# A change to a kernel

A Trainium2 kernel in raw Bass. Each change is traced through the code before it is run; then its result is given, and at the end why.

## The inputs

From the reference program:

~~~python
D_MODEL = 1024
BATCH = 1
SEQ = 1024
DEPTH = 2
N_MIXERS = 2
EPS = 1e-6
A_EXPAND = 2
A_WIDTH = A_EXPAND * D_MODEL
A_CHUNK = 128
A_HEADS = 16
A_HEAD_DIM = A_WIDTH // A_HEADS
B_GROUPS = ((128, 1), (512, 4), (2048, 16))
B_N_GROUPS = len(B_GROUPS)
B_HEADS = 16
B_HEAD_DIM = 64
B_WIDTH = B_HEADS * B_HEAD_DIM
B_QKV = B_N_GROUPS * 3 * B_WIDTH
B_TOTAL_HEADS = B_N_GROUPS * B_HEADS
REL_BUCKETS = 32
REL_EXACT = 8
REL_MAX_DISTANCE = 1024
N_A_LAYERS = (DEPTH + 1) // 2
N_B_LAYERS = DEPTH // 2
NEG_INF = -1e30
DEPTH_2 = 1
N_META = 16
CHUNK = 128
PAD = CHUNK - N_META
HEAD_DIM = 64
SB_HEADS = 4
SB_W = SB_HEADS * HEAD_DIM
SSD_HEADS = 8
SSD_W = SSD_HEADS * HEAD_DIM
SSD_GROUPS = 2
SSD_STATE = 128
SSD_CONV = 4
SSD_CONV_DIM = SSD_W + 2 * SSD_GROUPS * SSD_STATE
HG_HEADS = 4
HG_DK = 64
HG_DV = 64
HG_W = HG_HEADS * HG_DV
D_MIX = SB_W + SSD_W + HG_W
D_FF = 4 * D_MODEL
TINY = 1e-30
_first_inputs = second_inputs
_narrow_inputs = second_inputs
def setup_inputs(seed=0):
    out = dict(first_inputs(seed))
    for name, value in second_inputs(seed + 1).items():
        if name != "x":
            out[name + "_2"] = value
    return out
def setup_inputs(seed=0):
    import zlib
    import numpy as np
    out = dict(_drawn_inputs(seed))
    spreads = {}
    factors = {'ssd_D_2': 29.437}
    for name, (base, spread) in spreads.items():
        noise = np.random.default_rng([zlib.crc32(name.encode()), seed]).standard_normal(out[name].shape)
        drawn = base * np.exp(spread * noise) if base else spread * noise
        out[name] = jnp.asarray(drawn.astype(out[name].dtype))
    for name, factor in factors.items():
        out[name] = (out[name] * factor).astype(out[name].dtype)
    return out
~~~

## The kernel

This version passes the check below. Parts that the changes do not touch are left out, as marked.

~~~python
from contextlib import ExitStack
import numpy as np
import concourse.bass as bass
import concourse.mybir as mybir
F32 = mybir.dt.float32
F32R = mybir.dt.float32r
ACT = mybir.ActivationFunctionType
ALU = mybir.AluOpType
AX = mybir.AxisListType
P = 128
T = 1024
D = 1024
# ... lines 13 to 30 left out
    def sem(self, name):
        self.used.append(self.nc.alloc_semaphore(f"{self.name}_{name}"))
        return self.used[-1]
# ... lines 34 to 37 left out
def wait(eng, sem, value):
    if isinstance(value, int) and value <= 0:
        return
    eng.wait_ge(sem, value)
# ... lines 42 to 48 left out
class Chain:
    def __init__(self, eng, sem):
        self.eng, self.sem, self.base, self.n = eng, sem, 0, 0
# ... lines 52 to 55 left out
    def link(self, ins):
        ins.then_inc(self.sem, 1)
        self.n += 1
        self.eng.wait_ge(self.sem, self.base + self.n)
# ... lines 60 to 82 left out
    def load(self, sp, b, n, src, dst=None):
# ... lines 84 to 106 left out
META = 16
# ... lines 108 to 110 left out
WINDOW = 64
B_HEADS = 16
B_PAIRS = B_HEADS // 2
# ... lines 114 to 127 left out
        return tuple(st.sb(part, [P, KT, HALF], F32R) for part in ("hi", "lo"))
# ... lines 129 to 138 left out
class Pairs:
    BLOCKS = ("a11", "s2", "s3", "a12", "s1", "a22", "s4")
    N = 7
# ... lines 142 to 165 left out
    def add_three(self, dve, j):
        first, second = self.raws[j % 2]
        dve.wait_ge(self.summed, 4 * j + 1)
        self.nc.vector.tensor_tensor(first[:, 0:HALF], first[:, 0:HALF], self.spare[:, :], ALU.add).then_inc(self.summed, 1)
# ... lines 170 to 196 left out
def gmlp(nc, a, w, hi, lo, x_kept, inv, vhat, y_dram, x_out, vecs, tiles, ident, ones, yo, norms, blocks, next_blocks, y_of, over_w):
# ... lines 198 to 201 left out
    with Stage(nc, "ag") as st:
# ... lines 203 to 246 left out
        s_xn, s_sums, s_bhi, s_blo = (st.sem(n) for n in ("xn_s", "sums_s", "block_hi", "block_lo"))
# ... lines 248 to 376 left out
        def _(act):
            nc.scalar.preload_act_table_set(SQRT_SET)
            act.wait_ge(s_gain, 16)
            def part(k):
                act.wait_ge(s_x[k], 16)
                nc.scalar.activation(hi[:, k, :], x[:, k, :], ACT.Identity, scale=gain[:, k:k + 1]).then_inc(s_hi, 1)
# ... lines 383 to 699 left out
        def _(dve):
            nc.vector.memset(eps[:, :], EPS).then_inc(s_eps, 1)
            dve.wait_ge(s_gain, 16)
            def part(k):
                dve.wait_ge(s_hi, k + 1)
                nc.vector.scalar_tensor_tensor(lo[:, k, :], x[:, k, :], gain[:, k:k + 1], hi[:, k, :].bitcast(F32),
                                               ALU.mult, ALU.subtract).then_inc(s_lo, 1)
# ... lines 707 to 721 left out
            def block_lo(name):
                for c in range(2):
                    dve.wait_ge(s_bhi, 2 * made_hi.index(name) + c + 1)
                    nc.vector.tensor_tensor(blocks[name][1][:, 2 * c:2 * c + 2, :], part_of(name, c),
                                            blocks[name][0][:, 2 * c:2 * c + 2, :].bitcast(F32), ALU.subtract).then_inc(s_blo, 1)
# ... lines 727 to 740 left out
            for u in range(3, NV):
# ... lines 742 to 755 left out
                if u == 14:
                    block_lo("b11")
                    dve.wait_ge(s_sums, 2)
                    dve.wait_ge(s_blo, 2)
# ... lines 760 to 764 left out
                if u == NV - 1:
# ... lines 766 to 773 left out
                    dve.wait_ge(s_blo, 8)
# ... lines 775 to 977 left out
class Seven:
    ORDER = ("a11", "s3", "s1", "s2", "a22", "a12", "s4")
    N = 7
    def __init__(self, st, raws, ring, spare, scales):
# ... lines 982 to 986 left out
        self.loaded = {part: st.sem(f"in_{part}") for part in ("a21", "a11", "a22", "a12")}
        self.summed, self.hi_done, self.lo_done, self.multiplied = (st.sem(f"p_{n}") for n in ("summed", "hi_done", "lo_done", "multiplied"))
    def load(self, sp, j, part, unit):
        before = self.N * (j - 1)
        wait(sp, self.lo_done, before + {"a21": 2, "a11": 4, "a22": 5, "a12": 6}[part])
        if part in ("a11", "a12"):
            wait(sp, self.summed, 4 * j)
        cols = slice(0, HALF) if part in ("a11", "a21") else slice(HALF, KT * P)
        sp.dma_start(self.tile[part], unit[:, cols]).then_inc(self.loaded[part], 16)
    def landed(self, eng, j, part):
        eng.wait_ge(self.loaded[part], 16 * j + 16)
# ... lines 998 to 1012 left out
    def add_three(self, dve, j):
        t = self.tile
        dve.wait_ge(self.summed, 4 * j + 2)
        dve.wait_ge(self.lo_done, self.N * j + 1)
        self.plus(t["s2"], t["a11"], self.scales[j], t["s1"]).then_inc(self.summed, 1)
# ... lines 1018 to 1051 left out
def attention_tiles(nc):
    with Stage(nc, "at") as st:
        q = st.sb("q", [P, T])
        k_ = st.sb("k", [P, T + 2 * WINDOW])
        v = st.sb("v", [P, T // P + 1, P])
        near = [[st.sb(f"bias{h}{x}", [P, 256]) for x in range(3)] for h in range(2)]
        last = [[st.sb(f"bias2{h}", [P, P])] for h in range(2)]
# ... lines 1059 to 1062 left out
def dilated_attention(nc, a_in, w, hi, lo, x_kept, yo, over_yo, over_w, blocks, inv, inv_post, x_out, bias_dram, o_dram, lse_dram, lead, lead_sum, ident,
                      ones, post, pre):
    turns = 3 * B_PAIRS
    tiles = T // P
    SUB = 12
    width = (256, 256, 128)
    with Stage(nc, "da") as st:
        q_odd, k_odd, v, bias, logit, p, pt = over_yo
        v_new = [st.sb(f"v_new{b}", [P, T + 2 * WINDOW]) for b in range(2)]
# ... lines 1072 to 1075 left out
        for name in ("t2", "t3", "b22"):
            blocks[name] = tuple(st.sb(f"{name}_{part}", [P, KT // 2, HALF], F32R) for part in ("hi", "lo"))
        k_even = st.sb("k_even", [P, T + 2 * WINDOW])
        o = st.sb("o", [P, tiles, P])
        before = st.sb("before", [P, tiles, P])
# ... lines 1081 to 1103 left out
        m_x, sq_x, acc_x = [whole(o)[:, hs] for hs in halves], [whole(before)[:, hs] for hs in halves], spare
        th = [q_even, k_even]
        ym, xsq, xacc = [t[:, 0:HALF] for t in th], [t[:, HALF:T] for t in th], spare
        ysq = [v_new[0][:, hs] for hs in halves]
        yacc = whole(o)
        slot = [q_even[:, :], k_even[:, 0:T], v_new[0][:, 0:T], v_new[1][:, 0:T], yo[:, KT - 1, :], whole(o), q_even[:, :], k_even[:, 0:T]]
        n2, n3 = inv[:, first_half], inv[:, second_half]
        bx, by, bz, bv = (st.ps(f"b{n}", [P, HALF]) for n in "xyzv")
        qk = [st.ps(f"qk{b}", [P, HALF]) for b in range(2)]
        tr, pv = st.ps("tr", [P, HALF]), st.ps("pv", [P, HALF])
        early_bank, late_bank = (bx, bz, bv, by), (*qk, tr, pv)
# ... lines 1115 to 1122 stand in the diff
            st.sem(x) for x in ("sums", "block_hi", "block_lo", "x_copy", "z_copy", "n2_s", "n3_s", "c11_s", "c12_s", "c21_s", "c22_s"))
        s_lnd, s_share, s_lns, s_merge, s_before, s_stored, s_yt = (
            st.sem(x) for x in ("lnd_s", "share_s", "lns_s", "merge", "before_in", "stored", "yt"))
        s_yb = st.sems("yb_in", KT - 1)
        s_th, s_gate, s_lse, s_y, s_hi2, s_lo2 = (st.sem(x) for x in ("th_s", "gate_s", "lse_s", "y_s", "hi2_s", "lo2_s"))
        s_ym, s_yx, s_yhi, s_xsq, s_xacc, s_xtot, s_xln = (st.sem(x) for x in ("ym", "yx", "yhi", "xsq", "xacc", "xtot", "xln"))
        s_x, s_meta, s_mg, s_mhi, s_msq, s_ev, s_ysq, s_yacc, s_ytot, s_yln, s_ydone = (
            st.sem(x) for x in ("x_again", "meta_in", "meta_s", "meta_hi", "meta_sq", "y_out", "ysq_s", "yacc_s", "ytot_s", "yln_s", "ydone"))
        pairs = []
        for n in range(1, turns):
            pairs += ([("v", n)] if n % 2 == 0 else []) + [("qk", n)]
        pairs += [("gate", u) for u in range(0, KT, 2)]
        NP = len(pairs)
        NB = Seven.N * NP
        place = {pair: j for j, pair in enumerate(pairs)}
        gates = place["gate", 0]
        def unit(j, i):
# ... lines 1140 to 1142 left out
            return a_in["w_qkv"][3 * n + i if kind == "qk" else 3 * (n + i) + 2]
        raws, ring = over_w
        seven = Seven(st, raws, ring, spare[:, :], [0.125 if kind == "qk" else 1.0 for kind, n in pairs])
# ... lines 1146 to 1172 left out
        by_head = lambda t: t[:, :, :].rearrange("p t (h c) -> p (t h) c", h=2)
        part = lambda i: share[:, i:i + 1, :, :].rearrange("p a t h -> p (t h) a").broadcast_to([P, 2 * tiles, 64])
# ... lines 1175 to 1189 left out
        def dest(j, i, h):
# ... lines 1191 to 1193 left out
            g = n // B_PAIRS
            cut = GROUPS[g][0]
            if kind == "v":
                t = v_new[i][:, WINDOW:WINDOW + T]
            else:
                t = (q[n % 2][:, :], k_[n % 2][:, WINDOW:WINDOW + T])[i]
            return streams(t, g)[:, h * HALF // cut:(h + 1) * HALF // cut, :], lambda t_: t_.rearrange("p (l r) -> p l r", r=cut)
        def free_to_leave(eng, j, i):
            kind, n = pairs[j]
            if kind == "qk":
                if n == 1:
                    eng.wait_ge(s_zero, 1)
                wait(eng, s_qk, tiles * (n - 1))
            elif kind == "v":
                eng.wait_ge(s_vt, n - 1 + i)
            elif n == 0:
                eng.wait_ge(s_qk, tiles * (turns - 1))
            elif n == 2:
                eng.wait_ge(s_vt, turns)
            elif n == 4:
                eng.wait_ge(s_o, tiles * turns)
                if i:
                    eng.wait_ge(s_merge, MERGE * 2 * B_PAIRS)
            else:
                eng.wait_ge(s_gate, 1 + i)
        def attention_ready(pe, a):
            if a == 0:
                pe.wait_ge(s_pads, 1)
                pe.wait_ge(s_out, 8)
            else:
                pe.wait_ge(s_zero, 1)
                for sem in (s_c11, s_c12, s_c21, s_c22):
                    pe.wait_ge(sem, place["qk", a] + 1)
        def values_ready(pe, a):
            if a < 2:
                pe.wait_ge(s_pads, 1)
# ... lines 1230 to 1234 left out
        def _(sp):
# ... lines 1236 to 1240 left out
            def biases(a):
                ag, ahp = divmod(a, B_PAIRS)
                wait(sp, s_max, tiles * a)
                for h in range(2):
                    head = ag * B_HEADS + 2 * ahp + h
                    for x in range(BIAS_TILES[ag]):
                        tile = bias[ag][h][x]
                        if ag < 2:
                            c0 = WINDOW if x == 0 else 0
                            c1 = 192 if x == 1 else 256
                            sp.dma_start(tile[:, c0:c1], bias_dram[head, :, c0:c1]).then_inc(s_bias, 16)
                        else:
                            for u in range(2):
                                sp.dma_start(tile[64 * u:64 * u + 64, 64 * u:64 * u + 64], bias_dram[head, 0:64, 64:128]).then_inc(s_bias, 16)
            sp.dma_start(ident, a_in["cst"][:, 0:P]).then_inc(s_ident, 16)
# ... lines 1256 to 1265 left out
            sp.wait_ge(s_zero, 1)
            biases(0)
            for n in range(1, turns + 1):
                for s in range(SUB):
                    for blk in begun(work[n, s]):
                        block_loads(blk)
                    if s == 0 and 2 <= n <= B_PAIRS + 1:
                        sp.wait_ge(s_o, tiles * (n - 1))
                        for u in range(2):
                            sp.dma_start(bass.AP(o_dram.tensor, (n - 2) * P + u * 4 * P * D, [[D, P], [P * D, 4], [1, P]]),
                                         o[:, 4 * u:4 * u + 4, :]).then_inc(s_odma, 16)
# ... lines 1277 to 1280 left out
            sp.wait_ge(s_o, tiles * turns)
            sp.wait_ge(s_stored, 32 * (2 * B_PAIRS - 1))
# ... lines 1283 to 1285 left out
            for j in (9, 8):
                sp.wait_ge(seven.lo_done, NB - 2 if j == 9 else NB)
# ... lines 1288 to 1296 left out
        def _(pool):
# ... lines 1298 to 1300 left out
            def turn(n):
                ag, ahp = divmod(n - 1, B_PAIRS)
                bg, bhp = divmod(n - 2, B_PAIRS)
# ... lines 1304 to 1308 left out
                if ahp == 0 and ag == 1:
                    pool.wait_ge(s_l, 1)
                    pool.dma_start(lse_dram[0].rearrange("(m p) h -> p m h", p=P), den[:, 0, :, :]).then_inc(s_ldma, 16)
                    pool.wait_ge(s_ldma, 16)
                    for tile, rows in in_order(lse_old, lse_dram.tensor, 0, B_HEADS, B_HEADS, 1):
                        pool.dma_start(tile, rows).then_inc(s_lse, 16)
                    pool.wait_ge(s_odma, 32 * B_PAIRS)
                if ahp == 0 and ag == 2:
                    for tile, rows in in_order(lse_new, lse_dram.tensor, T * B_HEADS, B_HEADS, B_HEADS, 1):
                        pool.dma_start(rows, tile).then_inc(s_ldma, 16)
                    pool.wait_ge(s_ldma, 48)
# ... lines 1320 to 1323 left out
                if ag:
                    for tile, rows in in_order(before, o_dram.tensor, ahp * P + (ag - 1) * T * D, D, P, ag):
                        pool.dma_start(tile, rows).then_inc(s_before, 16)
# ... lines 1327 to 1336 left out
        def _(act):
# ... lines 1338 to 1342 left out
            def upper_x(k):
# ... lines 1344 to 1347 left out
                nc.scalar.activation(out, yo[:, k, second_half], ACT.Copy).then_inc(s_hi, 1)
            def first_exit(n):
                h, u = divmod(n, 4)
                act.wait_ge(s_std, n + 1)
                out = (q[0], k_[0][:, WINDOW:WINDOW + T], v_new[0][:, WINDOW:WINDOW + T], v_new[1][:, WINDOW:WINDOW + T])[u][:, halves[h]]
                src = (early_bank, late_bank)[h][u][:, :]
                nc.scalar.activation(out, src, ACT.Copy, scale=-0.125 if u == 0 else 1.0).then_inc(s_out, 1)
            def block_hi(name):
# ... lines 1356 to 1358 left out
                for c in range(2):
                    nc.scalar.activation(blocks[name][0][:, 2 * c:2 * c + 2, :], part_of(name, c), ACT.Copy).then_inc(s_bhi, 1)
            for u in range(2):
                act.wait_ge(w.loaded[u], 16 * (w.uses[u] + 2))
                nc.scalar.activation(v_w[u][0], w.raw[u][:, :].rearrange("p (k c) -> p k c", c=P), ACT.Copy).then_inc(w.hi_done[u], 1)
# ... lines 1364 to 1370 left out
            nc.scalar.activation(inv[:, second_half], pv[:, :], ACT.Ln, bias=eps[:, :], scale=1.0 / D).then_inc(s_ln, 1)
# ... lines 1372 to 1382 left out
            def block_work(n):
                if n + 3 < NB:
                    seven.split_hi(act, n + 3)
# ... lines 1386 to 1388 left out
                if r == 0:
                    wait(act, s_c12, j)
                    act.wait_ge(seven.multiplied, n)
                    nc.scalar.activation(n2, bx[:, :], ACT.Copy).then_inc(s_xc, 1)
                if r == 1:
                    wait(act, s_c22, j)
                    act.wait_ge(seven.multiplied, n)
                    nc.scalar.activation(n3, bz[:, :], ACT.Copy).then_inc(s_zc, 1)
                if r == 5:
                    free_to_leave(act, j, 0)
                    act.wait_ge(seven.multiplied, n)
                    out, view = dest(j, 0, 0)
                    nc.scalar.activation(out, view(bx[:, :]), ACT.Copy).then_inc(s_c11, 1)
# ... lines 1402 to 1415 left out
            def turn(n):
                a, b = n - 1, n - 2 - B_PAIRS
                ag, ahp = divmod(a, B_PAIRS)
                if n == B_PAIRS + 1:
                    act.wait_ge(s_exp, tiles * B_PAIRS)
                    act.wait_ge(s_rden, tiles * B_PAIRS)
                    nc.scalar.activation(den[:, 0, :, :], den[:, 0, :, :], ACT.Ln).then_inc(s_dln, 1)
                for s in range(SUB):
                    if b >= 0 and s == 0:
                        shares(b)
                    if b >= 0 and s == 3:
# ... lines 1427 to 1432 stand in the diff
                        act.wait_ge(s_t, c + 1)
                        wait(act, s_pv, c - 1)
                        wd = 4 * P if ag < 2 else 2 * P
                        nc.scalar.activation(pt[t % 2][:, 0:wd], tr[:, 0:wd], ACT.Copy).then_inc(s_pt, 1)
                    if 1 <= s < 1 + tiles:
                        t = s - 1
                        c = tiles * a + t
                        act.wait_ge(s_max, c + 1)
                        wait(act, s_t, c - 1)
                        wd = width[ag]
                        for hh in range(2):
                            last = nc.scalar.activation(p[t % 2][:, hh, 0:wd], logit[t % 2][:, hh, 0:wd], ACT.Exp, scale=-1.0,
                                                        bias=pair_max[:, t, hh:hh + 1],
                                                        accum_out=den[:, ag, t, 2 * ahp + hh:2 * ahp + hh + 1])
                        last.then_inc(s_exp, 1)
                if ag:
                    act.wait_ge(s_rden, tiles * n)
# ... lines 1450 to 1462 left out
            def upper(i):
                k, h = ups[i]
                act.wait_ge(s_y, y_done[k, h])
                nc.scalar.activation(hi[:, k, halves[h]], yo[:, k, halves[h]], ACT.Copy).then_inc(s_hi2, 1)
# ... lines 1467 to 1478 left out
            def split(j):
                b, n = use(j)
                w.split_hi(act, b, n, free=(seven.multiplied, NB - 2 + 2 * (j == 8)) if j < 10 else (w.multiplied[b], w.ran[b] + (j - 8) // 2))
            shares(2 * B_PAIRS - 1)
            for n in tail:
                block_work(n)
                if n == tail[0]:
                    sums(2 * B_PAIRS - 1)
                if TURNED <= n < TURNED + 6:
                    tanh(n - TURNED)
                if n == NB - 4:
                    act.wait_ge(seven.multiplied, NB - Seven.N + 1)
# ... lines 1491 to 1495 left out
                if n == NB - 1:
                    act.wait_ge(seven.multiplied, NB - 1)
# ... lines 1498 to 1507 left out
            nc.scalar.activation(lead[0], meta[:, :, :], ACT.Copy).then_inc(s_mhi, 1)
            for j in range(8, 24):
# ... lines 1510 to 1521 left out
                nc.scalar.activation(yo[:, c, halves[h]], out_bank[j % 4][:, :], ACT.Copy).then_inc(s_ev, 1)
# ... lines 1523 to 1535 left out
        def _(pe):
# ... lines 1537 to 1547 left out
            for u in range(4):
                w.split(pe, u % 2, u // 2)
                if u == 3:
                    first_products(u, 0, range(4))
                    pe.wait_ge(s_acc, KT - 1)
                    nc.tensor.matmul(pv[:, :], ones, acc_x[:, :], start=True, stop=True).then_inc(s_tot, 1)
# ... lines 1554 to 1565 left out
            def gemm(x):
# ... lines 1567 to 1569 left out
                if half == 0:
                    pe.wait_ge(seven.lo_done, n + 1)
# ... lines 1572 to 1575 left out
                if j == 0 and name in made_lo:
                    pe.wait_ge(s_blo, 2 * made_lo.index(name) + half + 1)
                last = seven.products(out[:, :], n, blocks[name], start, range(2 * half, 2 * half + 2))
                if half == 1:
                    last.then_inc(seven.multiplied, 1)
            def turn(n):
                a = n - 1
                ag = a // B_PAIRS
                wd = width[ag]
# ... lines 1585 to 1600 stand in the diff
                        t = s - 1
# ... lines 1602 to 1608 stand in the diff
                            hs = slice(64 * hh, 64 * hh + 64)
                            last = nc.tensor.matmul(qk[hh][:, 0:wd], q[a % 2][hs, t * P:t * P + P],
                                                    k_[a % 2][hs, k0:k0 + wd], start=True, stop=True)
                        last.then_inc(s_qk, 1)
                    if 3 <= s < 3 + tiles:
# ... lines 1614 to 1620 stand in the diff
                                i = hh * (wd // P) + x
                                last = nc.tensor.transpose(tr[:, i * P:i * P + P], p[t % 2][:, hh, x * P:x * P + P], ident)
                        last.then_inc(s_t, 1)
                    if 4 <= s < 4 + tiles:
# ... lines 1625 to 1631 stand in the diff
                                i = hh * (wd // P) + x
                                last = nc.tensor.matmul(pv[:, 64 * hh:64 * hh + 64],
                                                        pt[t % 2][:, i * P:i * P + P], v[:, t + x, 64 * hh:64 * hh + 64],
                                                        start=(x == 0), stop=(x == wd // P - 1))
                        last.then_inc(s_pv, 1)
            for n in range(1, turns + 1):
                turn(n)
            def turn_y(j):
                if j == 0:
                    pe.wait_ge(s_pt, tiles * turns)
                if j == 1:
                    pe.wait_ge(s_max, tiles * turns)
                    pe.wait_ge(s_o, tiles * turns)
# ... lines 1645 to 1647 left out
                else:
                    pe.wait_ge(s_merge, MERGE * 2 * B_PAIRS)
                for t in range(tiles):
                    src = yo[:, j, t * P:t * P + P] if j < KT - 1 else before[:, t, :]
                    last = nc.tensor.transpose(turned[j % 2][t // 4][:, (t % 4) * P:(t % 4) * P + P], src, ident)
# ... lines 1653 to 1673 left out
            pe.wait_ge(s_n2, NP)
            w.split(pe, *use(9))
            b_out(9, 0, order[:6], True)
            pe.wait_ge(s_c11, NP)
# ... lines 1678 to 1681 left out
            for j in range(10, 24):
                w.split(pe, *use(j))
                if j == 10:
                    pe.wait_ge(s_c21, NP)
                if j == 11:
                    pe.wait_ge(s_c12, NP)
# ... lines 1688 to 1698 left out
        def _(dve):
# ... lines 1700 to 1731 left out
            def block_lo(name):
                for c in range(2):
                    dve.wait_ge(s_bhi, 2 * made_hi.index(name) + c + 1)
                    nc.vector.tensor_tensor(blocks[name][1][:, 2 * c:2 * c + 2, :], part_of(name, c),
                                            blocks[name][0][:, 2 * c:2 * c + 2, :].bitcast(F32), ALU.subtract).then_inc(s_blo, 1)
# ... lines 1737 to 1743 left out
            for t2 in (k_even, v_new[0], v_new[1]):
                nc.vector.memset(t2[:, 0:WINDOW], 0.0)
                last = nc.vector.memset(t2[:, WINDOW + T:], 0.0)
            last.then_inc(s_pads, 1)
# ... lines 1748 to 1757 left out
            block_lo("t2")
            dve.wait_ge(s_blo, 4)
            dve.wait_ge(s_sums, 4)
            combine("t1", "t2", "b22", ALU.subtract)
            def block_work(n):
                if n + 3 < NB:
# ... lines 1764 to 1780 stand in the diff
                    nc.vector.tensor_tensor(n2, n2, by[:, :], ALU.subtract).then_inc(s_n2, 1)
# ... lines 1782 to 1787 stand in the diff
                    if second > 0:
# ... lines 1789 to 1795 stand in the diff
                        nc.vector.tensor_tensor(out, view(bz[:, :]), view(n2), ALU.add).then_inc(s_c21, 1)
                    else:
                        nc.vector.scalar_tensor_tensor(out, view(bz[:, :]), -1.0, view(n2), ALU.mult, ALU.subtract).then_inc(s_c21, 1)
                if r == 6:
                    free_to_leave(dve, j, 0)
                    dve.wait_ge(seven.multiplied, n)
                    out, view = dest(j, 0, 1)
# ... lines 1803 to 1810 left out
            dve.wait_ge(s_blo, 8)
# ... lines 1812 to 1814 left out
            nc.vector.memset(k_odd[:, 0:WINDOW], 0.0)
            nc.vector.memset(k_odd[:, WINDOW + T:], 0.0)
            nc.vector.memset(pad[:, :], 0.0).then_inc(s_zero, 1)
            def link(ins, b, i):
                ins.then_inc(s_merge, 1)
                dve.wait_ge(s_merge, MERGE * b + i + 1)
            def compare(b, ag, ahp):
                old = lse_old[:, :, 2 * ahp:2 * ahp + 2]
                dve.wait_ge(s_lnd, b + 1)
                dve.wait_ge(s_lse, 32 * ag)
                link(nc.vector.scalar_tensor_tensor(both[:, 0, :, :], lnd[:, :, :], -1.0, pair_max[:, :, :], ALU.mult, ALU.subtract), b, 0)
                link(nc.vector.tensor_tensor(top[:, :, :], both[:, 0, :, :], old, ALU.max), b, 1)
                link(nc.vector.tensor_tensor(both[:, 1, :, :], old, top[:, :, :], ALU.subtract), b, 2)
                link(nc.vector.tensor_tensor(both[:, 0, :, :], both[:, 0, :, :], top[:, :, :], ALU.subtract), b, 3)
            def weigh(b, bhp):
                dve.wait_ge(s_share, b + 1)
                link(nc.vector.tensor_tensor(wsum[:, :, :], share[:, 0, :, :], share[:, 1, :, :], ALU.add), b, 4)
                link(nc.vector.reciprocal(rsum[:, :, :], wsum[:, :, :]), b, 5)
                link(nc.vector.tensor_tensor(share[:, :, :, :].rearrange("p a t h -> p a (t h)"), share[:, :, :, :].rearrange("p a t h -> p a (t h)"),
# ... lines 1834 to 1844 stand in the diff
                ag, ahp = divmod(a, B_PAIRS)
                bhp = (n - 2) % B_PAIRS
                wd = width[ag]
# ... lines 1848 to 1861 stand in the diff
                        if t == 0:
                            dve.wait_ge(s_bias, bias_count(ag, ahp))
                        dve.wait_ge(s_qk, c + 1)
                        wait(dve, s_exp, c - 1)
                        nc.vector.memset(pad[:, :], 0.0)
                        L = GROUPS[ag][1]
                        x = 0 if ag == 2 or t % (L // P) == 0 else 1 if (t + 1) % (L // P) == 0 else 2
                        for hh in range(2):
                            last = nc.vector.tensor_tensor_reduce(
                                out=logit[t % 2][:, hh, 0:wd], in0=qk[hh][:, 0:wd], in1=bias[ag][hh][x][:, :],
# ... lines 1872 to 1879 stand in the diff
                        dve.wait_ge(s_exp, c + 1)
                        wait(dve, s_o, c - 1)
                        nc.vector.reciprocal(rden[:, t, :], den[:, ag, t, 2 * ahp:2 * ahp + 2]).then_inc(s_rden, 1)
                        dve.wait_ge(s_rden, c + 1)
                        dve.wait_ge(s_pv, c + 1)
                        if t == 0 and 1 <= a <= B_PAIRS:
                            dve.wait_ge(s_odma, 32 * a)
                        nc.vector.tensor_tensor(o[:, t, :].rearrange("p (h c) -> p h c", h=2),
                                                pv[:, 0:P].rearrange("p (h c) -> p h c", h=2),
                                                rden[:, t, :].rearrange("p (h a) -> p h a", a=1).broadcast_to([P, 2, 64]),
                                                ALU.mult).then_inc(s_o, 1)
                    if n == B_PAIRS + 1 and s == 1:
                        dve.wait_ge(s_dln, 1)
                        dve.wait_ge(s_keep, B_PAIRS)
                        nc.vector.tensor_tensor(den[:, 0, :, :], den[:, 0, :, :], nmax[:, :, :], ALU.subtract).then_inc(s_l, 1)
                dve.wait_ge(s_max, tiles * n)
                if ag == 0:
                    nc.vector.tensor_copy(nmax[:, :, 2 * ahp:2 * ahp + 2], pair_max[:, :, :]).then_inc(s_keep, 1)
                else:
                    compare(n - 1 - B_PAIRS, ag, ahp)
# ... lines 1900 to 1918 left out
                    last.then_inc(s_y, 1)
            def lower(i):
                k, h = ups[i]
                dve.wait_ge(s_hi2, i + 1)
                nc.vector.tensor_tensor(lo[:, k, halves[h]], yo[:, k, halves[h]], hi[:, k, halves[h]].bitcast(F32), ALU.subtract).then_inc(s_lo2, 1)
            for n in tail:
                block_work(n)
# ... lines 1926 to 1931 stand in the diff
                if n == NB - 3:
                    for i in range(3):
                        lower(i)
                if n == NB - 2:
                    w.split_lo(dve, *use(9))
                if n == NB - 1:
# ... lines 1938 to 1996 left out
META = 16
# ... lines 1998 to 2001 left out
SB_HEADS, HD = 4, 64
# ... lines 2003 to 2007 left out
class Ssd:
# ... lines 2009 to 2046 left out
    def pe(self, pe, i, ph):
        nc, t, ident, upto = self.nc, self.t, self.cst["ident"], self.cst["upto"]
# ... lines 2049 to 2096 left out
    def act(self, act, i, ph):
# ... lines 2098 to 2105 left out
        if ph == 2:
            act.wait_ge(self.s_xt, i + 1)
            nc.scalar.activation(t["x"], self.pX[:, :].rearrange("p (h d) -> p h d", h=SSD_HEADS), ACT.Copy).then_inc(self.s_x, 1)
# ... lines 2109 to 2120 left out
    def dve(self, dve, i, ph):
        nc, t, c, link = self.nc, self.t, self.first + i, self.chain.link
# ... lines 2123 to 2152 left out
        if ph == 4:
# ... lines 2154 to 2162 left out
            by_head = state.rearrange("p g (h d) -> p (g h) d", d=HD)
# ... lines 2164 to 2185 left out
def over_x_tiles(nc):
    with Stage(nc, "ox") as st:
        dist = over_same_bytes(nc, "ox_dist", [P, LEVELS, 2, P])
        vt = [st.sb(f"vt{b}", [P, 9, P]) for b in range(2)]
# ... lines 2190 to 2195 left out
def projection_and_sticks(nc, a, w, hi, lo, inv, x, x_again, x_out, over_x, heads, hg, keep, table, cst, proj, conv, o_cat, ident, ones):
# ... lines 2197 to 2200 left out
    qk, vs = (0, 1, 3, 4), (2, 5)
# ... lines 2202 to 2210 left out
    N = NS * SB_HEADS
# ... lines 2212 to 2218 left out
    with Stage(nc, "pr") as st:
        qn, kn = ([heads[:, 2 * b + i, :] for i in range(2)] for b in range(2))
        vt, rows, sd_tile = over_x
# ... lines 2222 to 2239 left out
        zero = st.sb("zero", [P, P - META])
# ... lines 2241 to 2260 left out
        (s_norm, s_par, s_table, s_m, s_xp, s_hi, s_lo, s_sq, s_acc0, s_tot, s_ln, s_inv, s_eps, s_zero, s_zout) = (
            st.sem(n) for n in ("norm", "par", "table_in", "m_s", "xp", "hi_s", "lo_s", "sq_s", "acc0", "tot_s", "ln_s", "inv_s", "eps_s", "zero_s", "zero_out"))
        (s_mm, s_ev, s_psq, s_blk, s_pb, s_r, s_nrm, s_vt, s_cm, s_cx, s_cl, s_ce, s_out, s_cc) = (
            st.sem(n) for n in ("mm", "ev_s", "psq", "blk", "pb_s", "r_s", "nrm_s", "vt_s", "cm", "ce_exp", "ce_ln", "ce_s", "out_s", "chain_c"))
        s_gone, s_rawout, s_scaled = st.sems("gone", 2), st.sems("raw_out", 3), st.sem("scaled")
        (s_z, s_a, s_e, s_l, s_sp, s_sum, s_acc, s_w, s_pv, s_oc, s_oq, s_oss, s_oln, s_orr, s_om, s_of, s_odma) = (
            st.sem(n) for n in ("z_s", "abs_s", "exp_s", "l_s", "sp_s", "sum_s", "acc_s", "w_s", "pv_s", "oc", "oq", "oss_s", "oln_s", "orr_s",
# ... lines 2268 to 2288 left out
        def _(sp):
# ... lines 2290 to 2299 left out
            sp.dma_start(keep["dsk"], bass.AP(a["d_skip"].tensor, 0, [[0, P], [1, SSD_HEADS]])).then_inc(s_sdp, 16)
            sp.dma_start(keep["gn"], bass.AP(a["ssd_gain"].tensor, 0, [[0, P], [1, 2 * GH * HD]])).then_inc(s_sdp, 16)
# ... lines 2302 to 2307 left out
            sp.wait_ge(s_zero, 1)
            for u0, n in ((U_Z, 8), (U_HF, 4)):
                sp.dma_start(proj[u0:u0 + n].rearrange("u p t -> p u t")[:, :, 0:P - META],
                             zero[:, :].rearrange("p (a t) -> p a t", a=1).broadcast_to([P, n, P - META])).then_inc(s_zout, 16)
            sp.dma_start(conv.rearrange("u p t -> p u t")[:, :, 0:P - META],
                         zero[:, :].rearrange("p (a t) -> p a t", a=1).broadcast_to([P, 8, P - META])).then_inc(s_zout, 16)
            def store(u):
                dst = conv[n_gated(u)] if is_x(u) else proj[units[u]]
                sp.wait_ge(s_out, n_gated(u) + 1)
                sp.dma_start(dst[:, P - META:], cy[u % 2][:, :]).then_inc(s_gone[u % 2], 16)
            def piece(p):
# ... lines 2319 to 2322 left out
                if j == 1:
# ... lines 2324 to 2327 left out
                    if u == HI:
                        sp.wait_ge(s_zout, 48)
                        sp.wait_ge(s_pv, N)
# ... lines 2331 to 2339 left out
            def slot(c):
                for p in in_slot(c):
                    piece(p)
                if c - 5 in ends:
# ... lines 2344 to 2346 left out
                    for t in range(4):
                        sp.dma_start(o_cat[(4 * qb + t) * P:(4 * qb + t + 1) * P, h * HD:(h + 1) * HD], o[qb][:, t, :]).then_inc(s_odma, 16)
# ... lines 2349 to 2605 left out
        def _(dve):
# ... lines 2607 to 2796 left out
            def distances():
                dve.wait_ge(h_cum, 1)
                flat = hg["cum"][:, :, :].rearrange("p h t -> p (h t)")
                for l in range(LEVELS):
                    B = 2 << l
                    half = B // 2
                    src = flat.rearrange("p (n b) -> p n b", b=B)
                    dst = hg["dist"][:, l, :, :].rearrange("p h t -> p (h t)").rearrange("p (n b) -> p n b", b=B)
# ... lines 2805 to 2846 left out
def gated_recurrence(nc, proj, gain, cst, keep, count, rows, x, x_in, o_cat, hg, one):
    NL = LEVELS + 1
    with Stage(nc, "hg") as st:
# ... lines 2850 to 2874 left out
        ident, levels, block64 = cst["ident"], cst["levels"], cst["block64"]
# ... lines 2876 to 3013 left out
        def _(dve):
# ... lines 3015 to 3029 left out
            def distances(n):
# ... lines 3031 to 3033 left out
                for l in range(LEVELS):
                    B = 2 << l
                    half = B // 2
                    src = flat.rearrange("p (n b) -> p n b", b=B)
                    dst = dist[:, l, :, :].rearrange("p h t -> p (h t)").rearrange("p (n b) -> p n b", b=B)
# ... lines 3039 to 3110 left out
class Hgrn:
# ... lines 3112 to 3136 left out
    def pe(self, pe, i, ph):
        nc, t, ident = self.nc, self.t, self.cst["ident"]
# ... lines 3139 to 3220 left out
    def output(self, dve, i):
        nc, o, link = self.nc, self.t["o"], self.chain.link
# ... lines 3223 to 3227 left out
    def dve(self, dve, i, ph):
        nc, t, link = self.nc, self.t, self.chain.link
# ... lines 3230 to 3245 left out
        if ph == 1:
            dve.wait_ge(self.s_cum, i + 1)
            wait(dve, self.s_dqk, i)
            for l in range(LEVELS):
                B = 2 << l
                half = B // 2
                blocks = lambda t3: t3.rearrange("p h (n b) -> p h n b", b=B)
                src, dst = blocks(t["cum"]), blocks(t["dist"][:, l, :, :])
# ... lines 3254 to 3297 left out
def output_and_mlp(nc, a, w, hi, lo, hi_f, lo_f, inv, x, proj, conv, o_cat, keep, cst, first, out):
    tiles, quarters, pairs = T // P, 4, KT // 2
    ident, ones = cst["ident"], cst["ones"]
# ... lines 3301 to 3312 left out
    with Stage(nc, "om") as st:
# ... lines 3314 to 3342 left out
        s_o = st.sems("o_in", tiles)
# ... lines 3344 to 3474 left out
        def _(dve):
# ... lines 3476 to 3496 left out
            def part(h, c):
                dve.wait_ge(s_hi2, KT * h + c + 1)
                nc.vector.scalar_tensor_tensor(lo[:, c, halves[h]], x[:, c, halves[h]], gain[:, c:c + 1], hi[:, c, halves[h]].bitcast(F32),
                                               ALU.mult, ALU.subtract).then_inc(s_lo2, 1)
# ... lines 3501 to 3563 left out
def build(nc, a, out):
    vhat = nc.dram_tensor("vhat", [A_HEADS, P, KT, P], F32).ap()
    vecs = nc.dram_tensor("vecs", [len(GROUPS) * B_HEADS, VEC], F32).ap()
    tiles = nc.dram_tensor("bias_tiles", [len(GROUPS) * B_HEADS, P, 2 * P], F32).ap()
    o_dram = nc.dram_tensor("o_groups", [len(GROUPS), T, D], F32).ap()
    lse_dram = nc.dram_tensor("lse_groups", [len(GROUPS), T, B_HEADS], F32).ap()
    proj = nc.dram_tensor("proj", [N_UNITS, P, L2], F32).ap()
    conv = nc.dram_tensor("conv", [8, P, L2], F32).ap()
# ... lines 3572 to 3577 left out
    with Stage(nc, "all") as top:
        ident = top.sb("ident", [P, P])[:, :]
# ... lines 3580 to 3605 left out
        with Stage(nc, "mixers") as st:
# ... lines 3607 to 3613 left out
            keep = {name: st.sb(name, shape).ap() for name, shape in shapes.items()}
# ... lines 3615 to 3683 left out
~~~

## The check

Each version is built for the chip and then run in the instruction-level simulator with its race detector on. The run must end, and the outputs must be finite and agree with the reference within bounds. A version can fail by a data race, a semaphore race, a deadlock, NaN or inf, wrong values, a read of memory that it has not written, or a refusal by the build. The simulator fills memory that was never written with NaN and refuses most reads of bytes that still belong to an earlier tile.

## Change 1, to the kernel above

~~~diff
--- before.py
+++ after.py
@@ -1115,8 +1115,8 @@
         out_bank, tr_bank, turned = (bx, by, bz, bv), (tr, pv, qk[0]), ((tr, pv), qk)
         v_w = [[lo[:, :, 256 * u + P * i:256 * u + P * i + P] for i in range(2)] for u in range(2)]
         b12 = [lo[:, 4 * i:4 * i + 4, second_half] for i in range(2)]
-        (s_vt, s_vts, s_qk, s_max, s_exp, s_t, s_pt, s_pv, s_rden, s_o, s_keep, s_bias, s_odma, s_pads, s_zero, s_l, s_ldma, s_dln) = (
-            st.sem(x) for x in ("vt", "vts", "qk_s", "max", "exp", "t", "pt_s", "pv_s", "rden_s", "o_s", "keep", "bias_s", "odma", "pads", "zero", "l", "ldma", "den_ln"))
+        (s_vt, s_vts, s_v8, s_v9, s_qk, s_max, s_exp, s_t, s_pt, s_pv, s_rden, s_o, s_keep, s_bias, s_odma, s_pads, s_zero, s_l, s_ldma, s_dln) = (
+            st.sem(x) for x in ("vt", "vts", "v8", "v9", "qk_s", "max", "exp", "t", "pt_s", "pv_s", "rden_s", "o_s", "keep", "bias_s", "odma", "pads", "zero", "l", "ldma", "den_ln"))
         s_ident, s_eps, s_m, s_xp, s_sq, s_acc, s_tot, s_ln, s_inv, s_kept, s_xh, s_hi, s_lo, s_std, s_out = (
             st.sem(x) for x in ("ident_in", "eps_s", "m_s", "xp", "sq_s", "acc_s", "tot_s", "ln_s", "inv_s", "kept", "xh", "hi_s", "lo_s", "std_mm", "std_out"))
         s_sums, s_bhi, s_blo, s_xc, s_zc, s_n2, s_n3, s_c11, s_c12, s_c21, s_c22 = (
@@ -1427,6 +1427,16 @@
                         sums(b)
                     for blk in begun(work[n, s]):
                         block_work(blk)
+                    if s == 0:
+                        act.wait_ge(s_v8 if ag < 2 else s_vt, n)
+                        wait(act, s_pv, tiles * a)
+                        if n == 1:
+                            act.wait_ge(s_blo, 8)
+                        nc.scalar.activation(v[:, 0:4, :], tr[:, :].rearrange("p (m c) -> p m c", c=P), ACT.Copy)
+                        nc.scalar.activation(v[:, 4:8, :], pv[:, :].rearrange("p (m c) -> p m c", c=P), ACT.Copy).then_inc(s_vts, 1)
+                    if s == 1 and ag < 2:
+                        act.wait_ge(s_vt, n)
+                        nc.scalar.activation(v[:, tiles, :], tr[:, 0:P], ACT.Copy).then_inc(s_v9, 1)
                     if 3 <= s < 3 + tiles:
                         t = s - 3
                         c = tiles * a + t
@@ -1585,16 +1595,18 @@
                 for s in range(SUB):
                     for x in work[n, s][0:1 if s == 0 else None]:
                         gemm(x)
+                    if s == 1 and ag < 2:
+                        pe.wait_ge(s_vts, n)
+                        nc.tensor.transpose(tr[:, 0:P], v_new[a % 2][:, tiles * P:tiles * P + P], ident).then_inc(s_vt, 1)
                     if s == 0:
                         values_ready(pe, a)
                         wait(pe, s_pt, tiles * a)
                         wait(pe, s_o, tiles * a)
-                        wait(pe, s_max, tiles * a)
-                        off, cnt = (0, tiles + 1) if ag < 2 else (WINDOW, tiles)
-                        for m in range(cnt):
-                            dst = (tr, pv, qk[0])[m // 4]
-                            last = nc.tensor.transpose(dst[:, (m % 4) * P:(m % 4) * P + P], v_new[a % 2][:, off + m * P:off + m * P + P], ident)
-                        last.then_inc(s_vt, 1)
+                        off = 0 if ag < 2 else WINDOW
+                        for m in range(tiles):
+                            last = nc.tensor.transpose((tr, pv)[m // 4][:, (m % 4) * P:(m % 4) * P + P],
+                                                       v_new[a % 2][:, off + m * P:off + m * P + P], ident)
+                        last.then_inc(s_v8 if ag < 2 else s_vt, 1)
                         for x in work[n, s][1:]:
                             gemm(x)
                     if 1 <= s < 1 + tiles:
@@ -1602,7 +1614,6 @@
                         c = tiles * a + t
                         if t == 0:
                             attention_ready(pe, a)
-                            pe.wait_ge(s_vts, n)
                         wait(pe, s_max, c)
                         k0 = t * P + (WINDOW if ag == 2 else 0)
                         for hh in range(2):
@@ -1614,7 +1625,9 @@
                         t = s - 3
                         c = tiles * a + t
                         pe.wait_ge(s_exp, c + 1)
-                        pe.wait_ge(s_vts, n)
+                        if t == 0:
+                            pe.wait_ge(s_vts, n)
+                            wait(pe, s_v9, min(n, 2 * B_PAIRS))
                         wait(pe, s_pt, c)
                         for hh in range(2):
                             for x in range(wd // P):
@@ -1625,7 +1638,6 @@
                         t = s - 4
                         c = tiles * a + t
                         pe.wait_ge(s_pt, c + 1)
-                        pe.wait_ge(s_vts, n)
                         wait(pe, s_o, c)
                         for hh in range(2):
                             for x in range(wd // P):
@@ -1764,17 +1776,18 @@
                     seven.split_lo(dve, n + 3)
                 j, r = divmod(n + 4, Seven.N)
                 if j < NP:
-                    if r == 1:
+                    if r == (0 if j else 1):
                         seven.add_lower(dve, j)
                         seven.add_left(dve, j)
+                    if r == 2:
+                        seven.add_three(dve, j)
                     if r == 3:
-                        seven.add_three(dve, j)
-                    if r == 4:
                         seven.add_four(dve, j)
                 j, r = divmod(n - 1, Seven.N)
                 if n < 1:
                     return
                 second = 1.0 if pairs[j][0] != "v" else -1.0
+                behind = 1 if j < NP - 1 else 0
                 if r == 3:
                     dve.wait_ge(s_xc, j + 1)
                     dve.wait_ge(seven.multiplied, n)
@@ -1782,6 +1795,7 @@
                     dve.wait_ge(s_zc, j + 1)
                     dve.wait_ge(s_n2, j + 1)
                     nc.vector.tensor_tensor(n3, n3, n2, ALU.add).then_inc(s_n3, 1)
+                if r == 3 + behind:
                     free_to_leave(dve, j, 1)
                     dve.wait_ge(s_n3, j + 1)
                     out, view = dest(j, 1, 1)
@@ -1789,7 +1803,7 @@
                         nc.vector.tensor_tensor(out, view(bv[:, :]), view(n3), ALU.add).then_inc(s_c22, 1)
                     else:
                         nc.vector.scalar_tensor_tensor(out, view(bv[:, :]), -1.0, view(n3), ALU.mult, ALU.subtract).then_inc(s_c22, 1)
-                if r == 4:
+                if r == 4 + behind:
                     dve.wait_ge(seven.multiplied, n)
                     out, view = dest(j, 1, 0)
                     if second > 0:
@@ -1834,11 +1848,12 @@
                                              rsum[:, :, :].rearrange("p (a t) h -> p a (t h)", a=1).broadcast_to([P, 2, 2 * tiles]), ALU.mult), b, 6)
             def own(b, bhp):
                 link(nc.vector.tensor_tensor(by_head(o), by_head(o), part(0), ALU.mult), b, 7)
+            def weigh_before(b, bhp):
+                dve.wait_ge(s_before, 32 * b + 32)
+                link(nc.vector.tensor_tensor(by_head(before), by_head(before), part(1), ALU.mult), b, 8)
             def add_before(b, bhp):
                 dve.wait_ge(s_lns, b + 1)
                 nc.vector.tensor_tensor(lse_new[:, :, 2 * bhp:2 * bhp + 2], top[:, :, :], lns[:, :, :], ALU.add)
-                dve.wait_ge(s_before, 32 * b + 32)
-                link(nc.vector.tensor_tensor(by_head(before), by_head(before), part(1), ALU.mult), b, 8)
                 link(nc.vector.tensor_tensor(before[:, :, :], before[:, :, :], o[:, :, :], ALU.add), b, 9)
             def turn(n):
                 a, b = n - 1, n - 2 - B_PAIRS
@@ -1848,14 +1863,6 @@
                 for s in range(SUB):
                     for blk in begun(work[n, s]):
                         block_work(blk)
-                    if s == 0:
-                        dve.wait_ge(s_vt, n)
-                        wait(dve, s_pv, tiles * a)
-                        nc.vector.tensor_copy(v[:, 0:4, :], tr[:, :].rearrange("p (m c) -> p m c", c=P))
-                        last = nc.vector.tensor_copy(v[:, 4:8, :], pv[:, :].rearrange("p (m c) -> p m c", c=P))
-                        if ag < 2:
-                            last = nc.vector.tensor_copy(v[:, 8, :], qk[0][:, 0:P])
-                        last.then_inc(s_vts, 1)
                     if 1 <= s < 1 + tiles:
                         t = s - 1
                         c = tiles * a + t
@@ -1872,8 +1879,8 @@
                                 scale=1.0, scalar=3e38, op0=ALU.add, op1=ALU.min,
                                 accum_out=pair_max[:, t, hh:hh + 1])
                         last.then_inc(s_max, 1)
-                    if b >= 0 and 1 <= s < 4:
-                        (weigh, own, add_before)[s - 1](b, bhp)
+                    if b >= 0 and 1 <= s < 5:
+                        (weigh, own, weigh_before, add_before)[s - 1](b, bhp)
                     if 4 <= s < 4 + tiles:
                         t = s - 4
                         c = tiles * a + t
@@ -1926,6 +1933,7 @@
                 if n == tail[0]:
                     weigh(2 * B_PAIRS - 1, B_PAIRS - 1)
                     own(2 * B_PAIRS - 1, B_PAIRS - 1)
+                    weigh_before(2 * B_PAIRS - 1, B_PAIRS - 1)
                     add_before(2 * B_PAIRS - 1, B_PAIRS - 1)
                 if TURNED <= n < TURNED + 6:
                     finish(n - TURNED)
~~~

### Trace

1. The hunks, in order.
- Semaphores `s_v8` and `s_v9` are new.
- ACT `turn`: at s==0 it copies `tr` and `pv` into `v[:, 0:8]` and increments `s_vts`. At s==1 (ag<2) it copies `tr[:, 0:P]` into `v[:, 8]` and increments `s_v9`.
- PE s==0: eight transposes into `tr`/`pv`; `s_max` wait and `qk[0]` use removed; increments `s_v8`, or `s_vt` for ag==2. PE s==1: ninth transpose into `tr[:, 0:P]`, increments `s_vt`.
- PE attention: the `s_vts` wait leaves the qk step; at s==3, t==0 it is joined by `s_v9`; it leaves the pv step.
- DVE `block_work`: the sums come one block earlier; the c22 and c21 exits come one block later except for the last pair.
- DVE merge: link 8 becomes `weigh_before` at s==3; `add_before` moves to s==4. The v copies leave DVE. The tail calls both.

2. Counts of the new semaphores. For n=1..16, PE gives `s_v8` n at s==0 and `s_vt` n at s==1. For n=17..24, `s_vt` comes at s==0. ACT waits `s_v8` for ag<2 and `s_vt` for ag==2, with n each time. `s_vts` gets 24, `s_v9` 16. PE waits `min(n, 2 * B_PAIRS)`: 1 at n=1, 16 at n=16, 16 at n=24. Each has one incrementing engine, so no wait can be met by a foreign increment.

3. Does the ninth transpose overwrite `tr` before ACT has read the first four blocks? PE s==1 has `pe.wait_ge(s_vts, n)`; the increment sits on the second ACT copy. ScalarE is strict FIFO and the increment fires on completion of that later instruction. The p transposes at s==3 rewrite `tr`; `s_v9` covers ACT's read for n≤16, and `s_vts` for n>16. The first pv matmul at s==4 follows the same waits, so ACT's read of `pv` is over. At s==0 PE rewrites `tr` behind `s_pt` 8a and `pv` behind `s_o` 8a.

4. `v` itself. ACT writes it after `wait(act, s_pv, tiles * a)`: 0 at n=1, 88 at n=12, 184 at n=24, so all earlier readers are done. `v[:, 8]` comes later on the same queue. PE reads v at s==4, after `s_vts` and `s_v9` at s==3; program order carries that to t=1..7. For ag==2, wd=128 gives x=0 only, so `v[:, t]` up to 7 suffices and block 8 is not needed.

5. `v` lies over `yo`. At n=1 DVE previously had its own history in front of the write. ACT now takes `act.wait_ge(s_blo, 8)`, which is the last count of the DVE lower parts and follows the DVE work queued before it. DVE itself takes `dve.wait_ge(s_blo, 8)` before it clears `k_odd`, another tile of `over_yo`. Lines 1812 to 1814, between the two, are left out. That every reader of those bytes is covered rests on this value.

6. Removed waits. PE's `s_max` 8a at s==0 guarded `qk[0]`, now unused there; the qk step at t=0 still waits `s_max` c=8a. DVE loses `s_vt`, and `s_pv` 8a. Its `logit` and `pair_max` writes keep `s_exp` c-1: on ACT, `logit[0]` was last read by tile c-2, and `pair_max[:, 0]` by tile c-8. Its `pv` reads keep `s_pv` c+1.

7. `v_new` reuse. `free_to_leave` for ("v", n) waits `s_vt` n-1+i. The `s_vt` n increment now follows all nine reads. The ninth reads columns 1024..1151 of 1152, in bounds, with pads written under `s_pads`.

8. Can the later `s_vt` close a cycle? At turn n, `s_vt` n needs PE s==1, which needs ACT's s==0 copies, which need `s_v8` and ACT's blocks of s==0. Pair v2 is j=1; its c22 exit was at block 11 and is now 12. The work table is not printed; by need, about 10.5 blocks fall in each turn (21 by the end of turn 2), putting block 12 near s==1 of turn 2 and 13 near s==2 or 3. While DVE waits for `s_vt` 2 at block 12, PE's gemm 12 needs `lo_done` 13, from DVE block 9. ACT's c11 exit at block 13 needs `s_vt` 1. ACT's use of `s_c22` comes only in the next pair. No printed line closes a ring.

9. Exits one block late. n=7j+5 gives c22, 7j+6 gives c21, 7j+7 gives c12 (r==6). `n3` is refilled only after `wait(act, s_c22, j)` and `n2` after `s_c12` j, on a DVE queue where c21 goes first. c21 still waits `multiplied`. `attention_ready` already needed c12, the latest. The PE bank-reuse waits are in lines left out; the exits' semaphores are unchanged. The last pair has `behind`=0. For the gate pair at j=36, c12 at block 259 is later than the moved exits, 257 and 258.

10. Sums one block early. For j≥1 `add_lower` runs at n=7j-4, after `split_lo(dve, n + 3)` = block 7j-1, the previous pair's s4. `add_three` runs at 7j-2 and waits `lo_done` 7j+1; split_lo of block 7j was queued at 7j-3, so no self-wait. `add_four` runs at 7j-1, when lo up to block 7j+2 (`lo_done` 7j+3) is queued. Its body is left out; if its target is s1's tile, that is exactly enough. The a22 load of pair j waits `lo_done` 7j-2, reached at DVE block 7j-6. For j=0 the first call stays at n=-3. ACT splits s3 at block 7j-2, after its sum.

11. Merge. Links still run 7, 8, 9 in order. `add_before` at s==4 stands above the `o[:, 0, :]` write in the same iteration, and link 9 waits for itself, so the previous o is consumed first. `lse_new` is written before link 9. ACT's `sums(b)` precedes `s_lns`; its body is left out, but link 8 no longer needs `s_lns`, which only loosens it. The tail calls links 8 and 9 too, so `s_merge` still reaches MERGE × 16.

12. Legality. ScalarE may read PSUM and write SBUF; `tr[:, :]` as [128, 4, 128] matches `v[:, 0:4, :]`. ninth block: [128, 128] on both sides. Two more semaphores; the total cannot be formed.

13. Weighing. No printed line gives a certain fault. The riskiest new access is ACT's first write of `v` over `yo`, closed by `s_blo` 8; the next risks are the tight `add_four` position and the unseen work table, either of which would show as deadlock. The forecast is that the version passes.

Verdict before the run: it passes the check (chance of passing: 77 in 100).

### Result

The version passed the check. It also gave the right result on a Trainium2 chip.

## Why change 1 passed

A near version failed with a data race:

~~~text
RaceCondition: Single-core race (core 0)
WRITE(at_v) without proper synchronization with prior op READ(all_yo) which is DVE instruction #650, but this WRITE is only synchronized with DVE instructions through #648.
Prior Instruction I-18063 : DVE TensorTensor wait:S[da_block_hi]>=8 out=[dt.float32r@nb_t4_lo_set+1024:[[2048, 128], [1, 1024]]] in=[dt.float32@all_yo_set+2048:[[8192, 128], [1024, 2], [1, 512]], dt.float32@nb_t4_hi_set+1024:[[2048, 128], [1, 1024]]] op=AluOpType.subtract  update:S[da_block_lo]++1
[cut]
~~~

From that version to this one:

~~~diff
--- before.py
+++ after.py
@@ -1431,4 +1431,6 @@
                         act.wait_ge(s_v8 if ag < 2 else s_vt, n)
                         wait(act, s_pv, tiles * a)
+                        if n == 1:
+                            act.wait_ge(s_blo, 8)
                         nc.scalar.activation(v[:, 0:4, :], tr[:, :].rearrange("p (m c) -> p m c", c=P), ACT.Copy)
                         nc.scalar.activation(v[:, 4:8, :], pv[:, :].rearrange("p (m c) -> p m c", c=P), ACT.Copy).then_inc(s_vts, 1)
~~~

The fragile spot is the first write of `v` in turn 1. `v` is unpacked from `over_yo`, so it lies on bytes of `yo`. Before the change DVE made that copy, behind its own `dve.wait_ge(s_blo, 8)`, which covers the `yo` reads in `block_lo`. The change removes the DVE copy and gives it to ACT, a separate instruction stream. ACT's other waits do not cover the last DVE read: `act.wait_ge(s_v8 if ag < 2 else s_vt, n)` is signalled by PE, which in turn 1 has waited for no `s_blo` count before those transposes, and `wait(act, s_pv, tiles * a)` is empty at a=0.

The near version lacked only the two added lines. Its message names the pair: WRITE(`at_v`) against READ(`all_yo`) by DVE #650, with order known only through #648. #650 is a `block_lo` subtract that waits `da_block_hi` for 8, reads `yo` and increments `da_block_lo`. `if n == 1:` with `act.wait_ge(s_blo, 8)` waits on that same semaphore, and the race is gone. The value 8 is also the one DVE awaits before clearing `k_odd`.

The rule comes from the skill pages (engines run in parallel and synchronize only through semaphores) and from the message. Another moved access, the ninth transpose into `tr`, is held back by `pe.wait_ge(s_vts, n)`, whose increment is on the second, later ACT copy.

The trace in hindsight. The forecast was right. Step 5 decided it: it saw that `v` lies over `yo`, that DVE's own history used to stand before the write, and that `s_blo` 8 replaces it. Step 5 left open whether every `yo` reader is covered, because lines 1812 to 1814 are left out; the pass settles that for the checker. Step 8 guessed the `work` table (about 10.5 blocks a turn), and step 10 rested on the unprinted body of `add_four`; the pass shows that neither deadlocks. Step 9 also left the PE bank-reuse waits unread.

To carry over. When a copy moves from one engine to another and its destination lies over another tensor's bytes, list the old engine's earlier reads of those bytes and check that the new engine waits for the last one's completion count.
